# A change to a kernel

A Trainium2 kernel in Tile for eight cores. Each change is traced through the code before it is run; then its result is given, and at the end why.

## The inputs

From the reference program:

~~~python
D_MODEL = 2048
BATCH = 1
SEQ = 512
DEPTH = 1
POOL_WINDOWS = (2, 4, 8, 16)
POOL_GROUPS = 4
POOL_GROUP_DIM = D_MODEL // 16
POOL_WIDTH = POOL_GROUPS * POOL_GROUP_DIM
GDN_HEAD_DIM = 128
GDN_HEADS = (3 * D_MODEL // 8) // GDN_HEAD_DIM
GDN_WIDTH = GDN_HEADS * GDN_HEAD_DIM
GDN_CONV = 4
GDN_CHUNK = 64
LRU_BLOCK_DIM = 128
LRU_WIDTH = D_MODEL - POOL_WIDTH - GDN_WIDTH
LRU_BLOCKS = LRU_WIDTH // LRU_BLOCK_DIM
LRU_CONV = 4
LRU_C = 8.0
IN_SIZES = (POOL_WIDTH, GDN_WIDTH, GDN_WIDTH, GDN_WIDTH, GDN_WIDTH, GDN_HEADS, GDN_HEADS, LRU_WIDTH, LRU_WIDTH)
IN_COLS = POOL_WIDTH + 4 * GDN_WIDTH + 2 * GDN_HEADS + 2 * LRU_WIDTH
D_FF = 3 * D_MODEL
FFN_CONV = 3
EPS = 1e-6
kernel_name = 'hymba_pool_gdn_rglru_convffn'
~~~

The reference program's inputs, by name, type and shape, before any split over the cores:

~~~text
x: bfloat16 [1, 512, 2048]
norm1_w: bfloat16 [1, 2048]
w_in: bfloat16 [1, 2048, 5132]
pool_w: bfloat16 [1, 4, 128, 128]
pool_b: bfloat16 [1, 4, 128]
pool_scale: bfloat16 [1, 512]
gdn_conv_w: bfloat16 [1, 4, 2304]
gdn_a_log: bfloat16 [1, 6]
gdn_dt_bias: bfloat16 [1, 6]
gdn_norm_w: bfloat16 [1, 128]
lru_conv_w: bfloat16 [1, 4, 768]
lru_conv_b: bfloat16 [1, 768]
lru_wa: bfloat16 [1, 6, 128, 128]
lru_ba: bfloat16 [1, 768]
lru_wx: bfloat16 [1, 6, 128, 128]
lru_bx: bfloat16 [1, 768]
lru_lambda: bfloat16 [1, 768]
w_out: bfloat16 [1, 2048, 2048]
norm2_w: bfloat16 [1, 2048]
ffn_up: bfloat16 [1, 2048, 12288]
ffn_conv_w: bfloat16 [1, 3, 6144]
ffn_down: bfloat16 [1, 6144, 2048]
final_norm_w: bfloat16 [2048]
~~~

## The kernel

This version passes the check below. Parts that the changes do not touch are left out, as marked.

~~~python
import numpy as np
import ml_dtypes
from concourse import mybir
import concourse.bass as bass
from concourse.mybir import AluOpType as A, ActivationFunctionType as F
BF = mybir.dt.bfloat16
F32 = mybir.dt.float32
GROUPS = [list(range(8))]
ALL8 = ("core_a", "core_b", "hbm")
LEVELS = (1, 2, 4, 8, 16, 32, 64)
EPS = 1e-6
def input_shard_spec():
    return {
        "x": (None, ALL8, None),
        "w_out": (None, None, ALL8),
        "ffn_down": (None, ALL8, None),
        "ffn_conv_w": (None, None, ALL8),
    }
def const_tables():
    p = np.arange(128)[:, None]
    q = np.arange(128)[None, :]
    ident = (p == q)
    cb1 = np.stack([ident, p <= q], 1).astype(ml_dtypes.bfloat16)
    masks = []
    for b in LEVELS:
# ... lines 26 to 39 left out
    for h in range(6):
        absel[h, h, 0] = 1
        absel[6 + h, h, 1] = 1
    band = np.zeros((8, 128, 3, 256))
    for c in range(8):
        w, base, t0 = (2, 4, 8, 16)[c % 4], 192 * (c // 4), 256 * (c // 4)
        for t in range(t0, t0 + 256):
            for s in range(max(0, t - w + 1), t + 1):
                band[c, (s - base) % 128, (s - base) // 128, t - t0] += 1.0 / min(t + 1, w)
            band[c, (t - base) % 128, (t - base) // 128, t - t0] -= 1
    return dict(cb1=cb1, cb2=cb2, sel=sel.astype(ml_dtypes.bfloat16), m16=m16, absel=absel,
                band=band.astype(ml_dtypes.bfloat16))
def kernel(tc, ins, outs):
    nc = tc.nc
    out = outs[0][0]
    V, S, G, T = nc.vector, nc.scalar, nc.gpsimd, nc.tensor
    dma = nc.sync.dma_start
    tabs = {k: nc.inline_tensor(v, name="tab_" + k) for k, v in const_tables().items()}
    pid = nc.sync.partition_id()
    h6 = pid % 6
    p4 = pid % 4
    thalf = nc.tensor.partition_id() // 4
    vpid = nc.vector.partition_id()
    vhalf = vpid // 4
    win = ins["w_in"][0].rearrange("(k p) f -> p k f", p=128)
    up = ins["ffn_up"][0].rearrange("(k p) f -> p k f", p=128)
    with (
        tc.sbuf_pool(name="keep", bufs=1) as keep,
        tc.psum_pool(name="ps", bufs=1) as pp,
        tc.manual_schedule(engines={mybir.EngineType.Activation, mybir.EngineType.SP, mybir.EngineType.PE, mybir.EngineType.DVE}),
    ):
        cnt = [0]
        def bank(i, dtype=F32, shape=None):
            cnt[0] += 1
            if shape is None:
                shape = [128, 512] if dtype == F32 else [128, 1024]
            return pp.tile(shape, dtype, name="bk%d_%d" % (i, cnt[0]), tag="bank%d" % i)
        rot = [0]
        def mm(dtype=F32, shape=None, at=None):
            rot[0] = (rot[0] + 1) % 4 if at is None else at
            return bank(rot[0], dtype, shape)
        fixed = {"k": 1, "xr": 2, "q": 1, "v": 3, "gr": 2, "z": 1}
        cfixed = {"k": 3, "xr": 0, "q": 1, "v": 3}
        kt = lambda shape, dtype, name: keep.tile(shape, dtype, name=name, tag=name)
        cb1 = kt([128, 2, 128], BF, "cb1")
        ident, trib = cb1[:, 0, :], cb1[:, 1, :]
        ones = kt([128, 128], BF, "ones")[:]
        onesf = kt([128, 128], F32, "onesf")[:]
        sel = kt([128, 4, 64], BF, "sel")
        m16 = kt([64, 64], F32, "m16")
        absel = kt([12, 2], F32, "absel")
# ... lines 91 to 95 left out
        PA = kt([128, 16], F32, "PA")
        PT = kt([128, 25], F32, "PT")
        y2_all = kt([128, 16, 512], BF, "y2_all")
        yl_all = y2_all[:, 0:8]
        yp_all = y2_all[:, 8:12].rearrange("p a f -> p (a f)").rearrange("p (r t) -> p r t", r=8)
        n2r = kt([2, 128], BF, "n2r")
        yg_all = kt([128, 8, 512], BF, "yg_all")
# ... lines 103 to 106 left out
        wout = kt([128, 16, 256], BF, "wout")
        upw = [[kt([128, 16, 256], BF, "upw%d_%d" % (gv, i)) if i < 1 else None for i in range(3)] for gv in range(2)]
        x1T = kt([128, 2, 512], BF, "x1T")
        early_cm = tc.sbuf_pool(name="early", bufs=1, reuse_waits="tile")
        early = early_cm.__enter__()
        shared = {"xt": "P0", "dua": "P0", "la": "P0", "ssr": "P0", "dla": "P1",
                  "m2": "P1", "sq": "P2", "tr": "P2", "nth": "P3", "wab": "P3",
                  "lnm": "P4", "lno": "P4", "lnt_k": "P4", "bi": "P5", "x1q": "P5", "yp": "tq",
                  "w_k": "W0", "w_gr": "W0", "w_xr": "W1", "w_z": "W1", "w_q": "W2", "w_pool": "W2",
                  "uT": "rk_k", "u": "sqt_k", "dT": "tv", "kkb": "dg2", "osq": "LB8", "th": "s_k", "tz": "skb", "tk": "kbT", "hh": "ti",
                  "ro": "UB2", "gz": "UB4", "ogt": "UB8", "x1s0": "LB1", "x1s1": "LB2", "ggr": "UB16", "mh": "LB4"}
        et = lambda shape, dtype, name: early.tile(shape, dtype, name=name, tag=shared.get(name, name))
        xt = et([128, 1024], BF, "xt")
        wab = et([128, 16, 12], BF, "wab")
        wb = {n: et([128, 16, 128], BF, "w_" + n) for n in ("q", "k", "v", "xr")}
        cb2 = et([128, 13, 128], BF, "cb2")
        band = et([128, 3, 256], BF, "band")
        poolw = et([128, 128], BF, "poolw")
        wawx = et([128, 2, 128], BF, "wawx")
        alog = et([128, 2], BF, "alog")
        hTm = [et([128, 4, 2, 64], BF, "hTm%d" % i) for i in range(2)]
        hT = [et([128, 8, 8, 64], BF, "hT%d" % i) for i in range(2)]
        ab_all = et([12, 8, 64], F32, "ab_all")
        rs = et([128, 8, 64], F32, "rs")
        xin = ins["x"][0]
        for h in range(2):
            dma(out=xt[64 * h:64 * h + 64, :], in_=xin[:, 1024 * h:1024 * h + 1024])
        S.dma_start(out=cb1[:], in_=tabs["cb1"][:, :, :])
        S.dma_start(out=n1r[:], in_=ins["norm1_w"][0].rearrange("(k p) -> k p", p=128))
        S.preload_act_table_set("natural_log_exp_and_others")
        c0 = 128 * h6
        dma(out=wab[:], in_=win[:, :, 3584:3596])
        dma(out=wb["k"][:], in_=win[:, :, bass.ds(1280 + 128 * h6, 128)])
        dma(out=prmA[0:12, :], in_=ins["gdn_conv_w"][0].rearrange("t (j h c) -> t j h c", j=3, c=128)[:, :, bass.ds(h6, 1), :].rearrange("t j a c -> (t j a) c"))
        dma(out=prmA[12:16, :], in_=ins["lru_conv_w"][0][:, bass.ds(c0, 128)])
        dma(out=absel[:], in_=tabs["absel"][:, bass.ds(h6, 1), :].rearrange("p a b -> p (a b)"))
        dma(out=alog[:, 0:1], in_=ins["gdn_a_log"][0:1, bass.ds(h6, 1)].partition_broadcast(128).rearrange("p a b -> p (a b)"))
        dma(out=alog[:, 1:2], in_=ins["gdn_dt_bias"][0:1, bass.ds(h6, 1)].partition_broadcast(128).rearrange("p a b -> p (a b)"))
        def load_up(gv, i, t):
            dma(out=t[:], in_=up[:, :, bass.ds(6144 * gv + 256 * i + 768 * pid, 256)])
        def load_w(name, src):
            wb[name] = et([128, 16, 128], BF, "w_" + name)
            dma(out=wb[name][:], in_=src)
        G.memset(onesf, 1.0)
        G.memset(ones, 1.0)
# ... lines 152 to 157 left out
        cc_cm = tc.collective(
            replica_groups=GROUPS,
            shared_outs=[hT[0][:], hT[1][:], rs[:], ab_all[:], xo[:], yl_all, yp_all, yg_all[:], x1_all[0][:], x1_all[1][:], ss_all[:]],
            sems=11)
        cc = cc_cm.__enter__()
        sems = iter(cc.sems)
        def bcast(dst, src, **kw):
            s = next(sems)
            inc = cc.remote_dma_broadcast_einops(dst, src, remote_sem=s, **kw)
            cc.wait_inc(s, inc, acquire=[dst])
# ... lines 168 to 198 left out
        V.tensor_tensor(abm[:], psab[0:12, 0:64], rso[0:12, :], A.mult)
        bcast(ab_all[:], abm[:], repeat="R p f -> S p R f")
        rsf = rs[:].rearrange("p r f -> p (r f)")
        V.tensor_copy(wb["xr"][0:1, 0, 0:1], abm[0:1, 0:1])
        dma(out=wb["xr"][:], in_=win[:, :, bass.ds(3596 + 128 * h6, 128)])
        dma(out=wb["q"][:], in_=win[:, :, bass.ds(512 + 128 * h6, 128)])
        for r, nm in ((1, "lru_conv_b"), (2, "lru_ba"), (3, "lru_bx"), (4, "lru_lambda")):
            dma(out=prmB[r:r + 1, :], in_=ins[nm][0:1, bass.ds(c0, 128)])
        dma(out=prmB[0:1, :], in_=ins["gdn_norm_w"][0:1, :])
        dma(out=prmB[5:6, :], in_=ins["pool_b"][0][bass.ds(p4, 1), :])
        dma(out=prmB[6:7, :], in_=ins["pool_scale"][0:1, bass.ds(128 * p4, 128)])
        dma(out=prmB[7:25, :], in_=ins["ffn_conv_w"][0].rearrange("t (m c) -> (t m) c", c=128))
        dma(out=cb2[:], in_=tabs["cb2"][:, :, :])
        dma(out=wb["v"][:], in_=win[:, :, bass.ds(2048 + 128 * h6, 128)])
        dma(out=wawx[:, 0, :], in_=ins["lru_wa"][0][bass.ds(h6, 1)].rearrange("a p c -> (a p) c"))
        dma(out=wawx[:, 1, :], in_=ins["lru_wx"][0][bass.ds(h6, 1)].rearrange("a p c -> (a p) c"))
        pprm = bank(5, BF)
        T.transpose(pprm[:, 0:16], prmA[:], ident[0:16, 0:16])
        V.tensor_copy(PA[:], pprm[:, 0:16])
        dg = et([128, 16, 128], BF, "dg")
        for j in (1, 0, 2):
            for t in range(4):
                V.tensor_scalar(dg[:, 4 * j + t, :], ident, PA[:, 3 * t + j:3 * t + j + 1], None, A.mult)
        for t in range(4):
            V.tensor_scalar(dg[:, 12 + t, :], ident, PA[:, 12 + t:13 + t], None, A.mult)
        col = lambda i: PT[:, i:i + 1]
        raw = {}
        for n in ("k", "q", "v", "xr"):
            raw[n] = et([128, 515], BF, "raw_" + n)
            G.memset(raw[n][:, 0:3], 0.0)
        pj = {}
        korder = [k for i in range(2) for k in range(16) if (k % 8) // 4 == i]
        def proj_part(n, a, b):
            if a == 0:
                pj[n] = mm(at=fixed.get(n))
            for i in range(a, b):
                k = korder[i]
                T.matmul(pj[n][:], lhsT=wb[n][:, k, :], rhs=hT[(k % 8) // 4][:, :, (k % 4) * 2 + k // 8, :], start=(i == 0), stop=(i == 15))
        def evac_raw(n):
            dst = raw[n][:, 3:515] if n in ("k", "q", "v", "xr") else raw[n][:]
            V.tensor_tensor(dst, pj[n][:], rsf, A.mult)
        pcv_ = {}
        def conv4(name, j):
            p = mm(at=cfixed[name])
            for t in range(4):
                T.matmul(p[:], lhsT=dg[:, 4 * j + t, :], rhs=raw[name][:, t:t + 512], start=(t == 0), stop=(t == 3))
            pcv_[name] = p
        units = []
        def xr_done():
            load_w("z", win[:, :, bass.ds(2816 + 128 * h6, 128)])
            dma(out=xr64[:], in_=xin.rearrange("r (s f) -> r s f", s=8))
        def q_done():
            load_w("pool", win[:, :, bass.ds(128 * p4, 128)])
            dma(out=band[:], in_=tabs["band"][bass.ds(pid, 1)].rearrange("a p b c -> (a p) b c"))
            dma(out=poolw[:], in_=ins["pool_w"][0][bass.ds(p4, 1)].rearrange("a p c -> (a p) c"))
            dma(out=wout[:], in_=ins["w_out"][0].rearrange("(k p) f -> p k f", p=128))
            dma(out=n2r[:], in_=ins["norm2_w"][0].rearrange("(k p) -> k p", p=128)[bass.ds(2 * pid, 2), :])
            dma(out=sel[:], in_=tabs["sel"][:, :, :])
            dma(out=m16[:], in_=tabs["m16"][0:64, :])
            for gv in range(2):
                load_up(gv, 0, upw[gv][0])
        xc = et([128, 512], BF, "xc")
        gr = et([128, 512], BF, "gr")
        gw = et([128, 512], F32, "gw")
        zz = et([128, 512], BF, "zz")
        raw["gr"], raw["z"] = gr, zz
        uT = et([128, 320], BF, "uT")
        pg2 = {}
        def gates():
            for i, n in enumerate(("r", "i")):
                pg2[n] = mm(at=2 if n == "r" else 0)
                T.matmul(pg2[n][:], lhsT=wawx[:, i, :], rhs=xc[:], start=True, stop=True)
        def pool_part(a, b):
            if a == 0:
                pj["pool"] = mm(at=0)
            for i in range(a, b):
                k = korder[i]
                T.matmul(pj["pool"][:, 0:320], lhsT=wb["pool"][:, k, :], rhs=hT[(k % 8) // 4][:, bass.ds(3 * thalf, 5), (k % 4) * 2 + k // 8, :],
                         start=(i == 0), stop=(i == 15))
        def conv_part(name, j, a, b):
            if a == 0:
                pcv_[name] = mm(at=cfixed[name])
            for t in range(a, b):
                T.matmul(pcv_[name][:], lhsT=dg[:, 4 * j + t, :], rhs=raw[name][:, t:t + 512], start=(t == 0), stop=(t == 3))
        U2 = lambda n, i, done=None: lambda: (proj_part(n, 2 * i, 2 * i + 2), done() if done and i == 7 else None)
        U8 = lambda n, done=None: [U2(n, i, done) for i in range(8)]
        C2 = lambda n, j: [lambda: conv_part(n, j, 0, 2), lambda: conv_part(n, j, 2, 4)]
        vv_, gg_, zz_ = U8("v"), U8("gr"), U8("z")
        cv_ = C2("v", 2)
        units += U8("xr", xr_done) + U8("q", q_done) + vv_[:2] + C2("xr", 3) + vv_[2:4] + [gates] + C2("q", 0) + vv_[4:] + gg_[:3]
        units += cv_ + gg_[3:] + zz_
        units += [lambda a=a: pool_part(a, a + 2) for a in range(0, 16, 2)]
        ui = [0]
        def fill(n):
            for _ in range(n):
                units[ui[0]]()
                ui[0] += 1
        proj_part("k", 0, 12)
        gs = et([128, 20, 4], F32, "gs")
        gb = et([128, 3, 4], BF, "gb")
        gcol = lambda i: gs[:, i, :]
        pab = bank(4)
        abf = ab_all[:].rearrange("p r f -> p (r f)")
        pabv = pab[:, 0:8].rearrange("p (n c) -> p n c", c=2)
        for n in range(4):
            T.matmul(pabv[:, n, :], lhsT=abf[:, 128 * n:128 * n + 128], rhs=absel[:], start=True, stop=True)
        proj_part("k", 12, 16)
        fill(2)
        load_w("gr", win[:, :, bass.ds(4364 + 128 * h6, 128)])
        al = et([128, 4], F32, "al")
        XA, XN, AB, E1, L1, SPL, GG, GC, GL, NB, EB, BE, EG, KBS, KDS, EGL, VBS, GH = range(18)
# ... lines 310 to 315 left out
        V.tensor_scalar(al[:, 3:4], al[:, 2:3], -1.0, None, A.mult)
        evac_raw("k")
        S.activation(gcol(E1), gcol(AB), F.Exp, scale=-1.0)
        S.activation(gcol(EB), gcol(NB), F.Exp)
        S.activation(gcol(L1), gcol(E1), F.Ln, bias=one1)
        S.preload_act_table_set("exp_and_others")
        V.scalar_tensor_tensor(gcol(SPL), gcol(XA), 0.0, gcol(L1), A.max, A.add)
        V.tensor_scalar(gcol(GG), gcol(SPL), al[:, 3:4], None, A.mult)
# ... lines 324 to 340 left out
        for n in range(4):
            T.matmul(pbr[:, 128 * n:128 * n + 128], lhsT=gb[:, 2, n:n + 1].to_broadcast([128, 128]), rhs=ident, start=True, stop=True)
        V.tensor_copy(gs[:, GC:GC + 2, :], pg[:, 0:8].rearrange("p (a b) -> p a b", a=2))
        fill(1)
        tk = et([128, 512], BF, "tk")
        sk = et([128, 512], BF, "s_k")
        S.activation(tk[:], pcv_["k"][:], F.Tanh, scale=0.5)
        S.preload_act_table_set("natural_log_exp_and_others")
        V.scalar_tensor_tensor(sk[:], tk[:], 1.0, pcv_["k"][:], A.add, A.mult)
        def l2norm_a(n, src, bk):
            sqt = et([128, 512], BF, "sqt_" + n)
            V.tensor_tensor(sqt[:], src[:], src[:], A.mult)
            pss = bank(bk)
            T.matmul(pss[:], lhsT=ones, rhs=sqt[:], start=True, stop=True)
            return pss
        pssk = l2norm_a("k", sk, 4)
        dua = et([128, 4, 128], F32, "dua")
        dla = et([128, 4, 128], F32, "dla")
        skb = et([128, 512], BF, "skb")
        for n in range(4):
            V.tensor_scalar(dla[:, n, :], pgr[:, 128 * n:128 * n + 128], gs[:, GC, n:n + 1], 0.0, A.subtract, A.max)
        relu_u = lambda n: S.activation(dua[:, n, :], pgr[:, 128 * n:128 * n + 128], F.Relu, scale=-1.0, bias=gs[:, GC, n:n + 1])
        relu_u(0)
        relu_u(1)
        V.tensor_tensor(skb[:], sk[:], pbr[:], A.mult)
        fill(2)
        pprm2 = mm(BF, at=0)
        T.transpose(pprm2[:, 0:25], prmB[:], ident[0:25, 0:25])
        V.tensor_copy(PT[:], pprm2[:, 0:25])
        V.tensor_tensor(gcol(KDS), gcol(GL), gcol(GC), A.subtract)
        lp = et([128, 8], F32, "lp")
        hb = et([128, 4], F32, "hb")
        V.tensor_scalar(lp[:, 0:1], col(4), -1.0, None, A.mult)
        V.tensor_tensor(lp[:, 1:2], lp[:, 0:1], col(4), A.max)
        V.tensor_scalar(hb[:, 0:2], PT[:, 2:4], 0.5, None, A.mult)
        V.tensor_scalar(hb[:, 2:3], PT[:, 0:1], 0.5, None, A.mult)
        V.tensor_tensor(hb[:, 3:4], PT[:, 5:6], PT[:, 6:7], A.mult)
        DU = et([128, 4, 128], BF, "DU")
        DL = et([128, 4, 128], BF, "DL")
        DUi = et([128, 4, 128], BF, "DUi")
        eGr = et([128, 512], BF, "eGr")
        bc4 = lambda m: m.unsqueeze(1).to_broadcast([128, 4, 128])
        lnt = et([128, 512], F32, "lnt_k")
        rk = et([128, 512], BF, "rk_k")
        fill(2)
        S.activation(lnt[:], pssk[:], F.Ln, bias=eps4)
        S.activation(rk[:], lnt[:], F.Exp, scale=-0.5)
        kT = et([128, 512], BF, "n_k")
        kbT = et([128, 512], BF, "kbT")
        V.tensor_tensor(kT[:], sk[:], rk[:], A.mult)
        V.tensor_tensor(kbT[:], skb[:], rk[:], A.mult)
        S.activation(DL[:], dla[:], F.Exp, scale=-1.0)
        relu_u(2)
        relu_u(3)
        S.activation(DU[:], dua[:], F.Exp, scale=-1.0)
        pkkL, pkkU = bank(5), bank(4)
        for n in range(4):
            c = slice(128 * n, 128 * n + 128)
            T.matmul(pkkL[:, c], lhsT=kbT[:, c], rhs=kT[:, c], start=True, stop=True)
        for n in range(4):
            c = slice(128 * n, 128 * n + 128)
            T.matmul(pkkU[:, c], lhsT=kT[:, c], rhs=kbT[:, c], start=True, stop=True)
        kkb = et([128, 4, 128], BF, "kkb")
        S.activation(kkb[:], pkkU[:].rearrange("p (n t) -> p n t", n=4), F.Copy)
        pkt = bank(7, BF)
        for n in range(4):
            c = slice(128 * n, 128 * n + 128)
            T.transpose(pkt[:, c], kT[:, c], ident)
        UB, LB = {}, {}
        for b in LEVELS[:-1]:
            UB[b] = et([128, 4, 128], BF, "UB%d" % b)
            LB[b] = et([128, 4, 128], BF, "LB%d" % b)
        U = et([128, 4, 128], BF, "U")
        L = et([128, 4, 128], BF, "L")
        R = et([128, 4, 128], BF, "R")
        Rt = et([128, 4, 128], BF, "Rt")
        LB[64] = L
        def lblock(e, b):
            e.tensor_tensor(LB[b][:], L[:], bc4(cb2[:, 7 + LEVELS.index(b), :]), A.mult)
        def ublock(e, b):
            e.tensor_tensor(UB[b][:], U[:], bc4(cb2[:, LEVELS.index(b), :]), A.mult)
        V.tensor_tensor(L[:], pkkL[:].rearrange("p (n t) -> p n t", n=4), DL[:], A.mult)
        lblock(V, 1)
        V.tensor_tensor(Rt[:], bc4(ident), LB[1][:], A.subtract)
        V.tensor_tensor(U[:], kkb[:], DU[:], A.mult)
        ublock(V, 1)
        V.tensor_tensor(R[:], bc4(ident), UB[1][:], A.subtract)
        for b in (2, 4, 8, 16, 32):
            lblock(G, b)
# ... lines 430 to 432 left out
        ktok = et([128, 4, 128], BF, "ktok")
        S.activation(ktok[:], pkt[:, 0:512].rearrange("p (n t) -> p n t", n=4), F.Copy)
        S.activation(lp[:, 2:3], lp[:, 1:2], F.Exp, scale=-1.0)
        S.activation(lp[:, 3:4], lp[:, 2:3], F.Ln, bias=one1)
        S.activation(eGr[:], pgr[:], F.Exp)
        S.activation(gcol(EG), gcol(GC), F.Exp)
        S.activation(gcol(KDS), gcol(KDS), F.Exp)
        S.activation(gcol(EGL), gcol(GL), F.Exp)
        S.preload_act_table_set("exp_and_others")
        V.tensor_tensor(gcol(KBS), gcol(BE), gcol(EG), A.mult)
        V.tensor_scalar(gcol(VBS), gcol(BE), 0.5, None, A.mult)
        V.scalar_tensor_tensor(lp[:, 4:5], lp[:, 0:1], 0.0, lp[:, 3:4], A.max, A.add)
        V.tensor_scalar(lp[:, 5:6], lp[:, 4:5], -4.0, None, A.mult)
        V.tensor_scalar(lp[:, 6:7], lp[:, 4:5], 4.0, None, A.mult)
        kv = et([128, 4, 256], BF, "kv")
        kd = et([128, 4, 128], BF, "kd")
        egI = et([128, 4, 128], BF, "egI")
        pb3 = lambda i: gs[:, i, :].unsqueeze(2).to_broadcast([128, 4, 128])
        fill(9)
        def inv_level(b, f1, f2, a1=None, d1=None, mid=None, d2=None):
            last = b == 64
            rows = R[:].rearrange("p n (j two b) -> p n j two b", two=2, b=b)
            rowst = Rt[:].rearrange("p n (j two b) -> p n j two b", two=2, b=b)
            py = bank(4, F32)
            pyv = py[:, 0:256].rearrange("p (n j b) -> p n j b", n=4, b=b)
            for n in range(4):
                T.matmul(pyv[:, n], lhsT=LB[b][:, n, :], rhs=rows[:, n, :, 1, :], start=True, stop=True)
            y = et([128, 4, 64], BF, "y%d" % (LEVELS.index(b) % 2))
            S.activation(y[:].rearrange("p n f -> p (n f)"), py[:, 0:256], F.Copy)
            if not last:
                pz = bank(5, F32)
                pzv = pz[:, 0:256].rearrange("p (n j b) -> p n j b", n=4, b=b)
                for n in range(4):
                    T.matmul(pzv[:, n], lhsT=UB[b][:, n, :], rhs=rowst[:, n, :, 0, :], start=True, stop=True)
                z = et([128, 4, 64], BF, "z%d" % (LEVELS.index(b) % 2))
                V.tensor_copy(z[:].rearrange("p n f -> p (n f)"), pz[:, 0:256])
            fill(f1)
            if a1:
                a1()
            if d1:
                d1()
            p1 = bank(6, F32)
            for n in range(4):
                T.matmul(p1[:, 64 * n:64 * n + 64], lhsT=Rt[:, n, :], rhs=y[:, n, :], start=True, stop=True)
            if not last:
                p2 = bank(7, F32)
                for n in range(4):
                    T.matmul(p2[:, 64 * n:64 * n + 64], lhsT=R[:, n, :], rhs=z[:, n, :], start=True, stop=True)
            V.tensor_tensor(rows[:, :, :, 1, :], rows[:, :, :, 1, :],
                            p1[:, 0:256].rearrange("p (n j b) -> p n j b", n=4, b=b), A.subtract)
            if not last:
                V.tensor_tensor(rowst[:, :, :, 0, :], rowst[:, :, :, 0, :],
                                p2[:, 0:256].rearrange("p (n j b) -> p n j b", n=4, b=b), A.subtract)
            if mid:
                mid()
            fill(f2)
            if d2:
                d2()
# ... lines 491 to 496 left out
        ixc = et([128, 512], BF, "ixc")
        qd = et([128, 512], BF, "qd")
        sqq = et([128, 512], BF, "sqt_q")
        att = et([128, 4, 128], BF, "att")
        mh = et([128, 512], BF, "mh")
        lnm = et([128, 512], F32, "lnm")
        bi = et([128, 512], F32, "bi")
        hh = et([128, 512], BF, "hh")
        th = et([128, 512], BF, "th")
        tz = et([128, 512], BF, "tz")
        st = {}
        def l2_a1():
            S.activation(xc[:], pcv_["xr"][:], F.Identity, bias=col(1))
        def l4_a1():
            S.activation(tr[:], pg2["r"][:], F.Tanh, scale=0.5, bias=hb[:, 0:1])
            S.activation(ti[:], pg2["i"][:], F.Tanh, scale=0.5, bias=hb[:, 1:2])
        def l4_d2():
            V.scalar_tensor_tensor(ixc[:], ti[:], 1.0, xc[:], A.add, A.mult)
            S.activation(tq[:], pcv_["q"][:], F.Tanh, scale=0.5)
        def l8_a1():
            S.activation(la[:], tr[:], F.Exp, scale=lp[:, 5:6], bias=lp[:, 5:6])
            S.activation(nth[:], tr[:], F.Tanh, scale=lp[:, 6:7], bias=lp[:, 6:7])
            G.tensor_tensor(m2[:], la[:], la[:], A.mult)
            G.tensor_tensor(m2[:], m2[:], nth[:], A.mult)
            G.tensor_tensor(m2[:], m2[:], nth[:], A.add)
            G.tensor_scalar(m2[:], m2[:], 1e-18, None, A.max)
        def l8_d1():
            V.scalar_tensor_tensor(q2[:], tq[:], 1.0, pcv_["q"][:], A.add, A.mult)
        def l16_a1():
            S.activation(sqq[:], q2[:], F.Square, scale=0.128)
            S.activation(tv[:], pcv_["v"][:], F.Tanh, scale=0.5)
            S.preload_act_table_set("natural_log_exp_and_others")
        def l16_d1():
            V.tensor_tensor(qd[:], q2[:], eGr[:], A.mult)
            G.tensor_tensor(kv[:, :, 0:128], ktok[:], pb3(KBS), A.mult)
            V.tensor_tensor(DUi[:], DU[:], bc4(trib), A.mult)
            G.tensor_tensor(kd[:], ktok[:], pb3(KDS), A.mult)
        def l16_mid():
            st["pat"] = mm(at=0)
            for n in range(4):
                c = slice(128 * n, 128 * n + 128)
                T.matmul(st["pat"][:, c], lhsT=kT[:, c], rhs=q2[:, c], start=True, stop=True)
        def l32_a1():
            S.activation(lnm[:], m2[:], F.Ln)
            S.activation(mh[:], lnm[:], F.Exp, scale=0.5, bias=lnquart)
            S.preload_act_table_set("exp_and_others")
        def l32_d1():
            V.scalar_tensor_tensor(v2[:], tv[:], 1.0, pcv_["v"][:], A.add, A.mult)
            G.memset(mh[:, 0:1], 0.25)
            G.tensor_tensor(bi[:], mh[:], ixc[:], A.mult)
        def l32_mid():
            V.tensor_tensor(att[:], st["pat"][:].rearrange("p (n t) -> p n t", n=4), DUi[:], A.mult)
            st["pvt"] = pvt = mm(BF, at=3)
            for n in range(4):
                c = slice(128 * n, 128 * n + 128)
                T.transpose(pvt[:, c], v2[:, c], ident)
        def l32_d2():
            evac_raw("gr")
        def l64_a1():
            for n in range(1, 3):
                S.activation(egI[:, n, :], ident, F.Copy, scale=gs[:, EGL, n:n + 1])
        cg = float(np.sqrt(2.0 / np.pi))
        def l64_d1():
            V.tensor_tensor(kv[:, :, 128:256], st["pvt"][:, 0:512].rearrange("p (n t) -> p n t", n=4), pb3(VBS), A.mult)
            V.scalar_tensor_tensor(gw[:], gr[:], 0.044715 * cg, gr[:], A.mult, A.mult)
            V.scalar_tensor_tensor(gw[:], gw[:], cg, gr[:], A.add, A.mult)
            S.activation(th[:], gw[:], F.Tanh)
            V.tensor_tensor_scan(hh[:], la[:], bi[:], 0.0, A.mult, A.add)
        yl = et([128, 512], BF, "yl")
        gr, zz = raw["gr"], raw["z"]
        inv_level(2, 2, 2, None, lambda: evac_raw("xr"), None, l2_a1)
        inv_level(4, 3, 3, l4_a1, lambda: evac_raw("q"), None, l4_d2)
        inv_level(8, 3, 3, l8_a1, l8_d1, None, lambda: evac_raw("v"))
        inv_level(16, 3, 3, l16_a1, l16_d1, l16_mid)
        inv_level(32, 3, 3, l32_a1, l32_d1, l32_mid, l32_d2)
        inv_level(64, 3, 0, l64_a1, l64_d1)
        evac_raw("z")
        V.scalar_tensor_tensor(gr[:], th[:], 1.0, gr[:], A.add, A.mult)
        V.tensor_tensor(yl[:], hh[:], gr[:], A.mult)
        S.activation(tz[:], zz[:], F.Tanh, scale=0.5)
        bcast(xo[:], xr64[:], rearrange="R p S f -> S p R f")
        bcast(yl_all, yl[:], repeat="R p f -> S p R f")
        pw = [bank(4), bank(5)]
        wcu = et([128, 4, 256], BF, "wcu")
        for n in range(4):
            T.matmul(pw[n // 2][:, 256 * (n % 2):256 * (n % 2) + 256], lhsT=R[:, n, :], rhs=kv[:, n, :], start=True, stop=True)
        S.activation(wcu[:, 0:2, :], pw[0][:].rearrange("p (n t) -> p n t", n=2), F.Copy)
        V.tensor_copy(wcu[:, 2:4, :], pw[1][:].rearrange("p (n t) -> p n t", n=2))
        S.preload_act_table_set("natural_log_exp_and_others")
        wc = lambda n: wcu[:, n, 0:128]
        uc = lambda n: wcu[:, n, 128:256]
        pA = bank(6)
        AT = et([128, 2, 128], BF, "AT")
        for n in (1, 2):
            T.matmul(pA[:, 128 * n - 128:128 * n], lhsT=wc(n), rhs=kd[:, n, :], start=True, stop=True)
        V.tensor_tensor(AT[:], egI[:, 1:3, :], pA[:, 0:256].rearrange("p (n t) -> p n t", n=2), A.subtract)
        st_ps = [bank(7), bank(4), bank(7)]
        SS = et([128, 3, 128], BF, "SS")
        def state(n):
            T.matmul(st_ps[n][:, 0:128], lhsT=kd[:, n, :], rhs=uc(n), start=True, stop=(n == 0))
            if n:
                T.matmul(st_ps[n][:, 0:128], lhsT=AT[:, n - 1, :], rhs=SS[:, n - 1, :], start=False, stop=True)
            V.tensor_copy(SS[:, n, :], st_ps[n][:, 0:128])
        state(0)
        pQ = bank(5)
        for n in range(1, 4):
            T.matmul(pQ[:, 128 * n - 128:128 * n], lhsT=wc(n), rhs=att[:, n, :], start=True, stop=True)
        Qe = et([128, 3, 128], BF, "Qe")
        state(1)
        V.tensor_tensor(Qe[:], qd[:, 128:512].rearrange("p (n t) -> p n t", n=3), pQ[:, 0:384].rearrange("p (n t) -> p n t", n=3), A.subtract)
        state(2)
        po = bank(6)
        for n in range(4):
            c = slice(128 * n, 128 * n + 128)
            T.matmul(po[:, c], lhsT=uc(n), rhs=att[:, n, :], start=True, stop=(n == 0))
            if n:
                T.matmul(po[:, c], lhsT=SS[:, n - 1, :], rhs=Qe[:, n - 1, :], start=False, stop=True)
        osq = et([128, 512], BF, "osq")
        S.activation(osq[:], po[:], F.Square)
        fill(3)
        pon = bank(5)
        T.matmul(pon[:], lhsT=ones, rhs=sqq[:], start=True, stop=False)
        T.matmul(pon[:], lhsT=ones, rhs=osq[:], start=False, stop=True)
        fill(5)
        lno = et([128, 512], F32, "lno")
        ro = et([128, 512], BF, "ro")
        V.scalar_tensor_tensor(zz[:], tz[:], 1.0, zz[:], A.add, A.mult)
        og = et([128, 512], BF, "ogt")
        V.scalar_tensor_tensor(og[:], po[:], hb[:, 2:3], zz[:], A.mult, A.mult)
        S.activation(lno[:], pon[:], F.Ln, scale=1.0 / 128, bias=epsq)
        S.activation(ro[:], lno[:], F.Exp, scale=-0.5)
        yg = et([128, 512], BF, "yg")
        V.tensor_tensor(yg[:], og[:], ro[:], A.mult)
        assert ui[0] == len(units), (ui[0], len(units))
        po1 = [bank(4), bank(7)]
        def out_lru(m):
            mc = slice(128 * m, 128 * m + 128)
            for j in range(6):
                T.matmul(po1[m][:], lhsT=wout[:, 10 + j, mc], rhs=yl_all[:, j, :], start=False, stop=False)
        def out_res(m):
            mc = slice(128 * m, 128 * m + 128)
            for r in range(8):
                T.matmul(po1[m][:, 64 * r:64 * r + 64], lhsT=xo[:, r, mc], rhs=ident[0:64, 0:64], start=(r == 0), stop=False)
        def out_more(m, src, base, n, stop):
            mc = slice(128 * m, 128 * m + 128)
            for j in range(n):
                T.matmul(po1[m][:], lhsT=wout[:, base + j, mc], rhs=src(j), start=False, stop=(stop and j == n - 1))
        bcast(yg_all[:], yg[:], repeat="R p f -> S p R f")
        V.tensor_tensor(uT[:].rearrange("p (r f) -> p r f", r=5), pj["pool"][:, 0:320].rearrange("p (r f) -> p r f", r=5),
                        rs[:, bass.ds(3 * vhalf, 5), :], A.mult)
        out_res(0)
        pu = mm(BF, at=2)
        for n in range(3):
            w = 128 if n < 2 else 64
            T.transpose(pu[0:w, 128 * n:128 * n + 128], uT[:, 128 * n:128 * n + w], ident)
        u = et([128, 3, 128], BF, "u")
        V.tensor_copy(u[:, 0:2], pu[:, 0:256].rearrange("p (n c) -> p n c", n=2))
        S.activation(u[0:64, 2], pu[0:64, 256:384], F.Copy)
        out_res(1)
        pd = mm(at=3)
        for n in range(3):
            w = 128 if n < 2 else 64
            T.matmul(pd[:, 0:256], lhsT=u[0:w, n, :], rhs=band[0:w, n, :], start=(n == 0), stop=(n == 2))
        dT = et([128, 256], BF, "dT")
        V.tensor_copy(dT[:], pd[:, 0:256])
        out_lru(0)
        py_ = mm(at=1)
        T.matmul(py_[:, 0:256], lhsT=poolw[:], rhs=dT[:], start=True, stop=True)
        yp = et([128, 256], BF, "yp")
        S.activation(yp[:], py_[:, 0:256], F.Identity, scale=col(6), bias=hb[:, 3:4])
        bcast(yp_all, yp[:], repeat="R p f -> S p R f")
        n2col = et([128, 2], F32, "n2col")
        pn2 = bank(5, BF)
        T.transpose(pn2[:, 0:2], n2r[:], ident[0:2, 0:2])
        V.tensor_copy(n2col[:], pn2[:, 0:2])
        out_lru(1)
        for m in range(2):
            out_more(m, lambda j: yg_all[:, j, :], 4, 6, False)
        x1s = [et([128, 512], BF, "x1s%d" % m) for m in range(2)]
        x1q = et([128, 2, 512], BF, "x1q")
        for m in range(2):
            out_more(m, lambda j: yp_all.rearrange("p (h g) t -> p g h t", h=2)[:, j], 0, 4, True)
            S.activation(x1s[m][:], po1[m][:], F.Copy, scale=n2col[:, m:m + 1])
            bcast(x1_all[m][:], x1s[m][:], repeat="R p f -> S p R f")
            V.tensor_copy(x1T[:, m, :], po1[m][:])
            V.tensor_tensor(x1q[:, m, :], x1T[:, m, :], x1T[:, m, :], A.mult)
# ... lines 683 to 686 left out
        V.tensor_copy(ssr[:], pq[0:1, :])
        bcast(ss_all[:], ssr[:], repeat="R p f -> S (R p) f")
        cc_cm.__exit__(None, None, None)
        early_cm.__exit__(None, None, None)
        late_cm = tc.sbuf_pool(name="late", bufs=1, reuse_waits="tile")
        late = late_cm.__enter__()
        lt = lambda shape, dtype, name: late.tile(shape, dtype, name=name, tag=name)
# ... lines 694 to 705 left out
        dma(out=down[:], in_=ins["ffn_down"][0].rearrange("(k p) f -> p k f", p=128))
# ... lines 707 to 710 left out
        def up_mm(f, gv, m):
            for r in range(8):
                T.matmul(pf[f, gv][:], lhsT=upw[gv][f // 2][:, 2 * r + m, 128 * (f % 2):128 * (f % 2) + 128], rhs=x1_all[m][:, r, :],
                         start=(m == 0 and r == 0), stop=(m == 1 and r == 7))
        for f in range(6):
# ... lines 716 to 719 left out
            if f == 2:
                pr2 = bank(6)
                T.matmul(pr2[:], lhsT=onesf[0:8, :], rhs=ss_all[:], start=True, stop=True)
                lr2 = lt([128, 512], F32, "lr2")
                r2 = lt([128, 512], BF, "r2")
# ... lines 725 to 757 left out
            def down_mm(t, j):
                if j == 0:
                    parts[t] = lt([128, 2048], BF, "part%d" % (t % 2))
                part = parts[t]
                p = bank(j)
                for f in range(6):
                    T.matmul(p[:], lhsT=act[f][:, 128 * t:128 * t + 128], rhs=down[:, f, 512 * j:512 * j + 512],
                             start=(f == 0), stop=(f == 5))
                if j % 2:
                    S.activation(part[:, 512 * j:512 * j + 512], p[:], F.Copy)
                else:
                    V.tensor_copy(part[:, 512 * j:512 * j + 512], p[:])
            def send(t):
                part = parts[t]
                own = part[:, bass.ds(vpid * 256, 256)]
                V.tensor_tensor(own, own, x1r[:, t, :], A.add)
                s = next(sems)
                inc = cc.remote_dma_broadcast_einops(e3[t], part[:], remote_sem=s, rearrange="R (S i) f -> S (R i) f")
                cc.wait_inc(s, inc, acquire=[e3[t]])
            def final_a(t):
                pf = fins[t] = bank(4 + 2 * (t % 2))
                for j in range(4):
                    T.matmul(pf[0:64, :], lhsT=sel[:, j, :], rhs=e3[t][:, 512 * j:512 * j + 512], start=(j == 0), stop=(j == 3))
                fs = lt([64, 4], F32, "fs%d" % t)
                fsq = lt([64, 512], BF, "fsq%d" % (t % 2))
                S.activation(fsq[:], pf[0:64, :], F.Square, accum_out=fs[:, 0:1])
                fins[t] = (pf, fs)
            def final_b(t):
                pf, fs = fins[t]
                pf2 = bank(5 + 2 * (t % 2))
                T.matmul(pf2[0:64, 0:1], lhsT=m16[:], rhs=fs[:, 0:1], start=True, stop=True)
                S.activation(fs[:, 1:2], pf2[0:64, 0:1], F.Ln, scale=1.0 / 2048, bias=eps_t[0:64, 0:1])
                S.activation(fs[:, 2:3], fs[:, 1:2], F.Exp, scale=-0.5)
                fo = lt([64, 512], BF, "fo%d" % t)
                V.scalar_tensor_tensor(fo[:], pf[0:64, :], fs[:, 2:3], fnw[:], A.mult, A.mult)
                s = next(sems)
                inc = cc.remote_dma_broadcast_einops(e4[t][:], fo[:], remote_sem=s, repeat="R p f -> S p R f")
                cc.wait_inc(s, inc, acquire=[e4[t][:]])
                dma(out=outv[t], in_=e4[t][:])
# ... lines 797 to 808 left out
~~~

## The check

Each version is built for the chip and then run in the instruction-level simulator with its race detector on. The run must end, and the outputs must be finite and agree with the reference within bounds. A version can fail by a data race, a semaphore race, a deadlock, NaN or inf, wrong values, a read of memory that it has not written, or a refusal by the build. The simulator fills memory that was never written with NaN and refuses most reads of bytes that still belong to an earlier tile. Tile gives a tile its slot at its first write; tiles of one tag take their slots in the order in which the code first writes them, while other ready work may be reordered; a deadlock over slots is found when the kernel is built.

## Change 1, to the kernel above

~~~diff
--- before.py
+++ after.py
@@ -58,7 +58,6 @@
     pid = nc.sync.partition_id()
     h6 = pid % 6
     p4 = pid % 4
-    thalf = nc.tensor.partition_id() // 4
     vpid = nc.vector.partition_id()
     vhalf = vpid // 4
     win = ins["w_in"][0].rearrange("(k p) f -> p k f", p=128)
@@ -66,7 +65,7 @@
     with (
         tc.sbuf_pool(name="keep", bufs=1) as keep,
         tc.psum_pool(name="ps", bufs=1) as pp,
-        tc.manual_schedule(engines={mybir.EngineType.Activation, mybir.EngineType.SP, mybir.EngineType.PE, mybir.EngineType.DVE}),
+        tc.manual_schedule(engines={mybir.EngineType.Activation, mybir.EngineType.SP, mybir.EngineType.PE, mybir.EngineType.DVE, mybir.EngineType.Pool}),
     ):
         cnt = [0]
         def bank(i, dtype=F32, shape=None):
@@ -78,7 +77,7 @@
         def mm(dtype=F32, shape=None, at=None):
             rot[0] = (rot[0] + 1) % 4 if at is None else at
             return bank(rot[0], dtype, shape)
-        fixed = {"k": 1, "xr": 2, "q": 1, "v": 3, "gr": 2, "z": 1}
+        fixed = {"k": 1, "xr": 2, "q": 1, "v": 3, "gr": 2, "z": 2}
         cfixed = {"k": 3, "xr": 0, "q": 1, "v": 3}
         kt = lambda shape, dtype, name: keep.tile(shape, dtype, name=name, tag=name)
         cb1 = kt([128, 2, 128], BF, "cb1")
@@ -114,7 +113,7 @@
                   "lnm": "P4", "lno": "P4", "lnt_k": "P4", "bi": "P5", "x1q": "P5", "yp": "tq",
                   "w_k": "W0", "w_gr": "W0", "w_xr": "W1", "w_z": "W1", "w_q": "W2", "w_pool": "W2",
                   "uT": "rk_k", "u": "sqt_k", "dT": "tv", "kkb": "dg2", "osq": "LB8", "th": "s_k", "tz": "skb", "tk": "kbT", "hh": "ti",
-                  "ro": "UB2", "gz": "UB4", "ogt": "UB8", "x1s0": "LB1", "x1s1": "LB2", "ggr": "UB16", "mh": "LB4"}
+                  "qd": "raw_k", "sqt_q": "hTm0", "yg": "UB32", "yl": "LB32", "egI": "hTm1", "ro": "UB2", "gz": "UB4", "ogt": "UB8", "x1s0": "LB1", "x1s1": "LB2", "ggr": "UB16", "mh": "LB4"}
         et = lambda shape, dtype, name: early.tile(shape, dtype, name=name, tag=shared.get(name, name))
         xt = et([128, 1024], BF, "xt")
         wab = et([128, 16, 12], BF, "wab")
@@ -247,7 +246,10 @@
         def xr_done():
             load_w("z", win[:, :, bass.ds(2816 + 128 * h6, 128)])
             dma(out=xr64[:], in_=xin.rearrange("r (s f) -> r s f", s=8))
+        hTw = [et([128, 5, 8, 64], BF, "hTw%d" % i) for i in range(2)]
         def q_done():
+            for i in range(2):
+                dma(out=hTw[i][:], in_=hT[i][:, bass.ds(3 * (pid // 4), 5), :, :])
             load_w("pool", win[:, :, bass.ds(128 * p4, 128)])
             dma(out=band[:], in_=tabs["band"][bass.ds(pid, 1)].rearrange("a p b c -> (a p) b c"))
             dma(out=poolw[:], in_=ins["pool_w"][0][bass.ds(p4, 1)].rearrange("a p c -> (a p) c"))
@@ -270,10 +272,10 @@
                 T.matmul(pg2[n][:], lhsT=wawx[:, i, :], rhs=xc[:], start=True, stop=True)
         def pool_part(a, b):
             if a == 0:
-                pj["pool"] = mm(at=0)
+                pj["pool"] = mm(at=1)
             for i in range(a, b):
                 k = korder[i]
-                T.matmul(pj["pool"][:, 0:320], lhsT=wb["pool"][:, k, :], rhs=hT[(k % 8) // 4][:, bass.ds(3 * thalf, 5), (k % 4) * 2 + k // 8, :],
+                T.matmul(pj["pool"][:, 0:320], lhsT=wb["pool"][:, k, :], rhs=hTw[(k % 8) // 4][:, :, (k % 4) * 2 + k // 8, :],
                          start=(i == 0), stop=(i == 15))
         def conv_part(name, j, a, b):
             if a == 0:
@@ -286,8 +288,7 @@
         vv_, gg_, zz_ = U8("v"), U8("gr"), U8("z")
         cv_ = C2("v", 2)
         units += U8("xr", xr_done) + U8("q", q_done) + vv_[:2] + C2("xr", 3) + vv_[2:4] + [gates] + C2("q", 0) + vv_[4:] + gg_[:3]
-        units += cv_ + gg_[3:] + zz_
-        units += [lambda a=a: pool_part(a, a + 2) for a in range(0, 16, 2)]
+        units += cv_ + gg_[3:] + [lambda a=a: pool_part(a, a + 2) for a in range(0, 16, 2)] + zz_
         ui = [0]
         def fill(n):
             for _ in range(n):
@@ -360,8 +361,6 @@
         for n in range(4):
             V.tensor_scalar(dla[:, n, :], pgr[:, 128 * n:128 * n + 128], gs[:, GC, n:n + 1], 0.0, A.subtract, A.max)
         relu_u = lambda n: S.activation(dua[:, n, :], pgr[:, 128 * n:128 * n + 128], F.Relu, scale=-1.0, bias=gs[:, GC, n:n + 1])
-        relu_u(0)
-        relu_u(1)
         V.tensor_tensor(skb[:], sk[:], pbr[:], A.mult)
         fill(2)
         pprm2 = mm(BF, at=0)
@@ -382,7 +381,7 @@
         bc4 = lambda m: m.unsqueeze(1).to_broadcast([128, 4, 128])
         lnt = et([128, 512], F32, "lnt_k")
         rk = et([128, 512], BF, "rk_k")
-        fill(2)
+        fill(4)
         S.activation(lnt[:], pssk[:], F.Ln, bias=eps4)
         S.activation(rk[:], lnt[:], F.Exp, scale=-0.5)
         kT = et([128, 512], BF, "n_k")
@@ -390,8 +389,8 @@
         V.tensor_tensor(kT[:], sk[:], rk[:], A.mult)
         V.tensor_tensor(kbT[:], skb[:], rk[:], A.mult)
         S.activation(DL[:], dla[:], F.Exp, scale=-1.0)
-        relu_u(2)
-        relu_u(3)
+        for n in range(4):
+            relu_u(n)
         S.activation(DU[:], dua[:], F.Exp, scale=-1.0)
         pkkL, pkkU = bank(5), bank(4)
         for n in range(4):
@@ -448,7 +447,7 @@
         kd = et([128, 4, 128], BF, "kd")
         egI = et([128, 4, 128], BF, "egI")
         pb3 = lambda i: gs[:, i, :].unsqueeze(2).to_broadcast([128, 4, 128])
-        fill(9)
+        fill(7)
         def inv_level(b, f1, f2, a1=None, d1=None, mid=None, d2=None):
             last = b == 64
             rows = R[:].rearrange("p n (j two b) -> p n j two b", two=2, b=b)
@@ -569,12 +568,19 @@
         inv_level(8, 3, 3, l8_a1, l8_d1, None, lambda: evac_raw("v"))
         inv_level(16, 3, 3, l16_a1, l16_d1, l16_mid)
         inv_level(32, 3, 3, l32_a1, l32_d1, l32_mid, l32_d2)
-        inv_level(64, 3, 0, l64_a1, l64_d1)
-        evac_raw("z")
+        inv_level(64, 3, 3, l64_a1, l64_d1)
         V.scalar_tensor_tensor(gr[:], th[:], 1.0, gr[:], A.add, A.mult)
         V.tensor_tensor(yl[:], hh[:], gr[:], A.mult)
-        S.activation(tz[:], zz[:], F.Tanh, scale=0.5)
         bcast(xo[:], xr64[:], rearrange="R p S f -> S p R f")
+        V.tensor_tensor(uT[:].rearrange("p (r f) -> p r f", r=5), pj["pool"][:, 0:320].rearrange("p (r f) -> p r f", r=5),
+                        rs[:, bass.ds(3 * vhalf, 5), :], A.mult)
+        pu = mm(BF, at=0)
+        for n in range(3):
+            w = 128 if n < 2 else 64
+            T.transpose(pu[0:w, 128 * n:128 * n + 128], uT[:, 128 * n:128 * n + w], ident)
+        u = et([128, 3, 128], BF, "u")
+        V.tensor_copy(u[:, 0:2], pu[:, 0:256].rearrange("p (n c) -> p n c", n=2))
+        S.activation(u[0:64, 2], pu[0:64, 256:384], F.Copy)
         bcast(yl_all, yl[:], repeat="R p f -> S p R f")
         pw = [bank(4), bank(5)]
         wcu = et([128, 4, 256], BF, "wcu")
@@ -582,9 +588,15 @@
             T.matmul(pw[n // 2][:, 256 * (n % 2):256 * (n % 2) + 256], lhsT=R[:, n, :], rhs=kv[:, n, :], start=True, stop=True)
         S.activation(wcu[:, 0:2, :], pw[0][:].rearrange("p (n t) -> p n t", n=2), F.Copy)
         V.tensor_copy(wcu[:, 2:4, :], pw[1][:].rearrange("p (n t) -> p n t", n=2))
-        S.preload_act_table_set("natural_log_exp_and_others")
+        fill(3)
         wc = lambda n: wcu[:, n, 0:128]
         uc = lambda n: wcu[:, n, 128:256]
+        pd = mm(at=3)
+        for n in range(3):
+            w = 128 if n < 2 else 64
+            T.matmul(pd[:, 0:256], lhsT=u[0:w, n, :], rhs=band[0:w, n, :], start=(n == 0), stop=(n == 2))
+        dT = et([128, 256], BF, "dT")
+        V.tensor_copy(dT[:], pd[:, 0:256])
         pA = bank(6)
         AT = et([128, 2, 128], BF, "AT")
         for n in (1, 2):
@@ -598,12 +610,16 @@
                 T.matmul(st_ps[n][:, 0:128], lhsT=AT[:, n - 1, :], rhs=SS[:, n - 1, :], start=False, stop=True)
             V.tensor_copy(SS[:, n, :], st_ps[n][:, 0:128])
         state(0)
+        fill(2)
         pQ = bank(5)
         for n in range(1, 4):
             T.matmul(pQ[:, 128 * n - 128:128 * n], lhsT=wc(n), rhs=att[:, n, :], start=True, stop=True)
         Qe = et([128, 3, 128], BF, "Qe")
         state(1)
         V.tensor_tensor(Qe[:], qd[:, 128:512].rearrange("p (n t) -> p n t", n=3), pQ[:, 0:384].rearrange("p (n t) -> p n t", n=3), A.subtract)
+        evac_raw("z")
+        S.activation(tz[:], zz[:], F.Tanh, scale=0.5)
+        S.preload_act_table_set("natural_log_exp_and_others")
         state(2)
         po = bank(6)
         for n in range(4):
@@ -613,11 +629,14 @@
                 T.matmul(po[:, c], lhsT=SS[:, n - 1, :], rhs=Qe[:, n - 1, :], start=False, stop=True)
         osq = et([128, 512], BF, "osq")
         S.activation(osq[:], po[:], F.Square)
-        fill(3)
+        py_ = mm(at=1)
+        T.matmul(py_[:, 0:256], lhsT=poolw[:], rhs=dT[:], start=True, stop=True)
+        yp = et([128, 256], BF, "yp")
+        S.activation(yp[:], py_[:, 0:256], F.Identity, scale=col(6), bias=hb[:, 3:4])
+        bcast(yp_all, yp[:], repeat="R p f -> S p R f")
         pon = bank(5)
         T.matmul(pon[:], lhsT=ones, rhs=sqq[:], start=True, stop=False)
         T.matmul(pon[:], lhsT=ones, rhs=osq[:], start=False, stop=True)
-        fill(5)
         lno = et([128, 512], F32, "lno")
         ro = et([128, 512], BF, "ro")
         V.scalar_tensor_tensor(zz[:], tz[:], 1.0, zz[:], A.add, A.mult)
@@ -642,29 +661,9 @@
             for j in range(n):
                 T.matmul(po1[m][:], lhsT=wout[:, base + j, mc], rhs=src(j), start=False, stop=(stop and j == n - 1))
         bcast(yg_all[:], yg[:], repeat="R p f -> S p R f")
-        V.tensor_tensor(uT[:].rearrange("p (r f) -> p r f", r=5), pj["pool"][:, 0:320].rearrange("p (r f) -> p r f", r=5),
-                        rs[:, bass.ds(3 * vhalf, 5), :], A.mult)
         out_res(0)
-        pu = mm(BF, at=2)
-        for n in range(3):
-            w = 128 if n < 2 else 64
-            T.transpose(pu[0:w, 128 * n:128 * n + 128], uT[:, 128 * n:128 * n + w], ident)
-        u = et([128, 3, 128], BF, "u")
-        V.tensor_copy(u[:, 0:2], pu[:, 0:256].rearrange("p (n c) -> p n c", n=2))
-        S.activation(u[0:64, 2], pu[0:64, 256:384], F.Copy)
         out_res(1)
-        pd = mm(at=3)
-        for n in range(3):
-            w = 128 if n < 2 else 64
-            T.matmul(pd[:, 0:256], lhsT=u[0:w, n, :], rhs=band[0:w, n, :], start=(n == 0), stop=(n == 2))
-        dT = et([128, 256], BF, "dT")
-        V.tensor_copy(dT[:], pd[:, 0:256])
         out_lru(0)
-        py_ = mm(at=1)
-        T.matmul(py_[:, 0:256], lhsT=poolw[:], rhs=dT[:], start=True, stop=True)
-        yp = et([128, 256], BF, "yp")
-        S.activation(yp[:], py_[:, 0:256], F.Identity, scale=col(6), bias=hb[:, 3:4])
-        bcast(yp_all, yp[:], repeat="R p f -> S p R f")
         n2col = et([128, 2], F32, "n2col")
         pn2 = bank(5, BF)
         T.transpose(pn2[:, 0:2], n2r[:], ident[0:2, 0:2])
~~~

### Trace

1. Hunks in order.
   - `thalf` goes.
   - Pool joins `manual_schedule`.
   - `fixed["z"]` goes from bank 1 to 2.
   - New tags: `qd` on raw_k, `sqt_q` on hTm0, `yg` on UB32, `yl` on LB32, `egI` on hTm1.
   - `hTw[0..1]`, [128,5,8,64] BF, filled by SP DMAs in `q_done`.
   - `pool_part` uses bank 1 and reads `hTw`; pool units now precede z units.
   - `relu_u(0)`, `relu_u(1)` move after the DL Exp; fills change 2→4 and 9→7.
   - `inv_level(64, 3, 3, ...)`; `evac_raw("z")`, `tz` and the natural-log table preload move down, behind Qe.
   - uT, pu (bank 2→0), u, pd (bank 3), dT, py_ (bank 1), yp and its `bcast` move up; `fill(3)` and `fill(2)` are placed among the state steps.

2. Does the unit count still meet `assert ui[0] == len(units)`? Units: xr 0-7, q 8-15, v0-1 16-17, conv xr 18-19, v2-3 20-21, gates 22, conv q 23-24, v4-7 25-28, gr0-2 29-31, conv v 32-33, gr3-7 34-38, pool 39-46, z 47-54: 55. Old printed fills: 2+1+2+2+9 = 16, levels 4+6+6+6+6+3 = 31, then 3+5 = 8; 55, so the hidden lines contain no fill. New: 2+1+2+4+7 = 16, levels 34, then 3+2 = 5; also 55.

3. Bank hand-overs on PE, run by hand. Is some bank reopened before its old reader is written?
   - Units 0-7 put xr in bank 2; unit 8 opens q in bank 1, now inside `fill(4)`. The k product in bank 1 was read by `evac_raw("k")` earlier.
   - Level 2: units 16-17 open v in bank 3 (conv k was read by `tk` and `sk`); then `evac_raw("xr")`; 18-19 conv xr in bank 0, after the `PT` copy.
   - Level 4: unit 22 gates take bank 2 (xr evacuated) and bank 0 (xc already written from it); q evacuated, 23-24 conv q in bank 1.
   - Level 8: v finishes at 28, `q2` reads bank 1, 29-31 gr in bank 2, v evacuated.
   - Level 16: 32-33 conv v in bank 3; `pat` in bank 0 after `ti` read it; 35-37 gr.
   - Level 32: 38 ends gr; 39-40 open pool in bank 1, whose last reader was `q2`. `att` reads `pat`; `pvt` takes bank 3 after `v2`; 41-43 pool; `evac_raw("gr")` frees bank 2.
   - Level 64: 44-46 end pool; `kv` reads `pvt`; f2 runs 47-49, z in bank 2.
   - Afterwards: uT reads bank 1; `pu` in bank 0 (`pat` gone); `fill(3)` runs z 50-52; `pd` in bank 3 (`pvt` gone); `fill(2)` runs 53-54; `evac_raw("z")` follows; `py_` takes bank 1 after uT. Each old reader precedes its bank's reopening.

4. Bank 1 opened earlier for q: can `pgr`, still read by `eGr` later, sit there? Its bank line is left out. While it is live, `pprm2` takes 0, xr 2, pkkL 5, pkkU 4, pkt 7, and conv k holds 3 until `sk`. That leaves 6 or 1. Level 2's `p1 = bank(6)` opens after `eGr`, so 6 is consistent; the printed lines show no use of 1. This remains a small unknown.

5. Can z and pool disturb each other's sums? The Trainium skill's PSUM page says a first matmul clears written bits over one bank and its quadrants; pool uses bank 1 and z bank 2. Within a bank only one group is open at a time.

6. `hTw`: who writes it, and are the values right? `dma(out=hTw[i][:], in_=hT[i][:, bass.ds(3 * (pid // 4), 5), :, :])` runs at unit 15. For pid 0-3 the range is 0..4, for 4-7 it is 3..7, within 8. Source and destination are both 128 partitions by 2560 contiguous elements. The pool matmul reads `hTw[...][:, :, (k % 4) * 2 + k // 8, :]`: k=0 index 0, k=9 index 3, k=15 index 7; 5×64 = 320 columns, as before. The DMA emission precedes unit 39, so Tile orders write before read; and it follows the acquisition of `hT`, which the k products already read.

7. Is a register offset into SBUF legal for this DMA? `pid` belongs to SP, which issues it. The Trainium skill's DMA page says entry 0 of the descriptor-generation table is the SBUF base, so an SBUF address through that path exists. Partition comes from dim 0 and the later dims stay in the row.

8. New tags: is any old tile still wanted after the new tile's first write?
   - raw_k: last read by conv k before `tk`; `qd` is first written in `l16_d1`; 512 elements in a 515-element slot.
   - hTm0 and hTm1: their visible role is as tiles allocated beside `hT`, and their uses are in left-out lines before the k projection's neighbours; `sqq` comes at level 16, `egI` at level 64, each 1024 bytes. Should a broadcast be the reader, source reuse of that kind also occurs for `part%d` with `t % 2`.
   - UB32 and LB32 are read last in `inv_level(32)`; `yl` follows level 64, `yg` later.
   - Moved tiles: uT on rk_k (read by kT, kbT), u on sqt_k, dT on tv (read by `v2`), yp on tq (read by `q2`), tz on skb (read by kbT). Every one is dead.
   - `egI[:, 1:3]` is the only part read and both slices are written.

9. Pool in program order: does a Pool instruction wait on something emitted behind it? Its stream includes memsets, `lblock` 2..32 after L, the m2 chain after `la` and `nth`, kv and kd after ktok, KBS, KDS, then `mh[:, 0:1]` after the Exp, then `bi`. Every producer is written earlier in the code, and step 8 leaves no backwards slot wait. The scan on Vector waits for `bi`, emitted before it. Cross-core Pool reads stay semaphore-ordered by Tile.

10. Moved ScalarE work. Relu now runs after DL, still before `DU` reads `dua`; P0's next tile `la` comes at level 8. `tz` Tanh runs with the exp set active, before the natural-log preload; Ln follows it. Identity for yp runs in the natural-log set, as a filler function by the ScalarE page, and Square already ran in that set.

11. `u[0:64, 2]` alone is written in the third slice, and pd's third trip has w = 64, so `u[64:128, 2]` stays unread. `zz` is written by `evac_raw("z")` before `tz` and before the `zz` update. `band` and `poolw` were loaded in `q_done`.

12. Semaphores: every `bcast` takes its own `next(sems)`; yp now precedes yg, identically on all eight cores. The count of broadcasts is unchanged, and yp_all and yg_all are separate bytes. Last `mm` before the left-out tail is still `at=1`, so a rotating call there sees the same state.

13. Space: hTw adds 10240 bytes; five tags save 1024 each; net 5120 per partition. The total needs left-out allocations, so it cannot be formed; a refusal is possible but not shown.

14. Weighing: no printed line leads to a fault. The riskiest new access is the dynamic SBUF copy into `hTw`, closed by its in-range `bass.ds(3 * (pid // 4), 5)` and its emission before unit 39. Remaining doubt lies in space and the hidden bank of `pgr`. The forecast is a pass.

Verdict before the run: it passes the check (chance of passing: 82 in 100).

### Result

The version passed the check.

## Why change 1 passed

A near version deadlocked:

~~~text
concourse.bass_interp.DeadlockException: Deadlock detected!
Tile bk0_46_731 (needed by I-732, InstMatmult from kernel.py::278) is waiting for a slot of tag 'bank0' of pool 'ps' (bufs=1); all of that tag's slots are held by bk0_43_704.
If the tiles on a line above must be live at the same time, raise bufs= for their tag or give some of them another tag.
Core 0, ins I-733, InstMatmult from kernel.py::278 deadlocked waiting for instruction I-732, InstMatmult from kernel.py::278 to start in instruction I-733
Core 0, ins I-734, InstMatmult from kernel.py::278 deadlocked waiting for instruction I-733, InstMatmult from kernel.py::278 to start in instruction I-734
[cut]
~~~

From that version to this one:

~~~diff
--- before.py
+++ after.py
@@ -78,5 +78,5 @@
             rot[0] = (rot[0] + 1) % 4 if at is None else at
             return bank(rot[0], dtype, shape)
-        fixed = {"k": 1, "xr": 2, "q": 1, "v": 3, "gr": 2, "z": 1}
+        fixed = {"k": 1, "xr": 2, "q": 1, "v": 3, "gr": 2, "z": 2}
         cfixed = {"k": 3, "xr": 0, "q": 1, "v": 3}
         kt = lambda shape, dtype, name: keep.tile(shape, dtype, name=name, tag=name)
@@ -273,5 +273,5 @@
         def pool_part(a, b):
             if a == 0:
-                pj["pool"] = mm(at=0)
+                pj["pool"] = mm(at=1)
             for i in range(a, b):
                 k = korder[i]
@@ -575,5 +575,5 @@
         V.tensor_tensor(uT[:].rearrange("p (r f) -> p r f", r=5), pj["pool"][:, 0:320].rearrange("p (r f) -> p r f", r=5),
                         rs[:, bass.ds(3 * vhalf, 5), :], A.mult)
-        pu = mm(BF, at=2)
+        pu = mm(BF, at=0)
         for n in range(3):
             w = 128 if n < 2 else 64
@@ -630,5 +630,5 @@
         osq = et([128, 512], BF, "osq")
         S.activation(osq[:], po[:], F.Square)
-        py_ = mm(at=0)
+        py_ = mm(at=1)
         T.matmul(py_[:, 0:256], lhsT=poolw[:], rhs=dT[:], start=True, stop=True)
         yp = et([128, 256], BF, "yp")
~~~

The easiest place to break is PE's in-order stream at unit 39, where `pool_part(0, 2)` opens a bank. The change puts pool before z, so this falls in the first fill of `inv_level(32, ...)`, ahead of `l32_mid`. Bank 0 then holds `st["pat"]`, opened in `l16_mid` and read only by `V.tensor_tensor(att[:], st["pat"]...)` in `l32_mid`.

The near version had `pj["pool"] = mm(at=0)`. Its `bk0_46_731` waits for `bk0_43_704`. The names fit: after `pat` (43), only `bank(4)` and `bank(5)` of level 32 open (44, 45), then pool (46). The pool matmul needs `att`. On Vector `att` stands behind the `rows` update, which needs `p1`, whose matmuls stand on PE behind the pool matmul. That closes the cycle.

`pj["pool"] = mm(at=1)` prevents it: bank 1's last tile is conv q, whose readers `tq` (`l4_d2`) and `q2` (`l8_d1`) both precede unit 39. The deciding rule, from the message and the code, is that, with one slot per tag and fixed engine order, a new tile must never wait for a reader of the old tile that itself depends on work queued behind the new tile's first write. In the kernel before the change z ran first, so pool opened at unit 47, after `att`, and bank 0 was safe.

The trace in hindsight. Step 3 decided it: with pool opening in bank 1 at unit 39, `q2` had already read the old tile, while `pat` in bank 0 was still to be read by `att`. No trace step that bears on the result is false; step 1 is loose in placing `fill(3)` among the state steps, since it stands before `state(0)` and only `fill(2)` is among them. Recounted: 16 + 34 + 5 = 55 units; 10240 bytes added for `hTw` against 5 × 1024 saved. Step 4 (bank of `pgr`), the hTm part of step 8 and the space sum in step 13 rested on left-out lines; the pass settles all three for build and simulator. It also settles there that the dynamic SBUF copy into `hTw` in step 7 is accepted; no chip run is shown.

To carry over. When queued matmul units are reordered under a manual schedule with one slot per PSUM bank, recount at which fill each unit opens its bank, and check that the old tile's last reader does not depend on matmuls issued after that opening.
